# A change to a kernel

A Trainium2 kernel in raw Bass. Each change is traced through the code before it is run; then its result is given, and at the end why.

## The inputs

From the reference program:

~~~python
D_MODEL = 1024
BATCH = 1
SEQ = 256
DEPTH = 2
CHUNK = 64
HEAD_DIM = 64
ROPE_THETA = 10000.0
NORM_EPS = 1e-6
A_GROUPS = 4
A_WIDTH = A_GROUPS * HEAD_DIM
A_BLOCK = 128
B_Q_HEADS = 8
B_KV_HEADS = 2
B_WINDOW = 128
B_WIN_CHUNKS = B_WINDOW // CHUNK
C_HEADS = 4
C_LATENT = 128
C_IDX_HEADS = 4
C_IDX_DIM = 64
C_TOPK_MAX = 256
C_Q_BLOCK = 128
D_GROUPS = 4
D_GROUP_DIM = 64
D_WIDTH = D_GROUPS * D_GROUP_DIM
D_POOL_SIZES = (2, 4, 8, 16)
N_BRANCH = 4
FFN_HIDDEN = ((-(-8 * D_MODEL // 3) + 255) // 256) * 256
IN_SIZES = (
    2 * A_WIDTH,
    B_Q_HEADS * HEAD_DIM,
    B_KV_HEADS * HEAD_DIM,
    B_KV_HEADS * HEAD_DIM,
    C_HEADS * HEAD_DIM,
    C_LATENT,
    C_IDX_HEADS * C_IDX_DIM,
    C_IDX_DIM,
    C_IDX_HEADS,
    D_WIDTH,
    N_BRANCH * D_MODEL,
)
IN_WIDTH = int(sum(IN_SIZES))
kernel_name = 'hybrid_gated_streaming_block'
~~~

The reference program's inputs, by name, type and shape:

~~~text
x: float32 [1, 256, 1024]
positions: int32 [1, 256]
norm_mix: float32 [2, 1024]
w_in: float32 [2, 1024, 6340]
a_v_gain: float32 [2, 256]
a_w_spatial: float32 [2, 4, 128, 128]
a_b_spatial: float32 [2, 4, 128]
a_w_out: float32 [2, 256, 1024]
b_q_gain: float32 [2, 64]
b_k_gain: float32 [2, 64]
b_sinks: float32 [2, 8]
b_w_out: float32 [2, 512, 1024]
c_q_gain: float32 [2, 64]
c_k_gain: float32 [2, 64]
c_latent_gain: float32 [2, 128]
c_w_uk: float32 [2, 128, 64]
c_w_uv: float32 [2, 128, 64]
c_w_out: float32 [2, 256, 1024]
d_w_group: float32 [2, 4, 64, 64]
d_scale: float32 [2, 256]
d_w_out: float32 [2, 256, 1024]
w_o: float32 [2, 1024, 1024]
norm_ffn: float32 [2, 1024]
w_gate_up: float32 [2, 1024, 5632]
w_down: float32 [2, 2816, 1024]
~~~

## The kernel

This version passes the check below. Parts that the changes do not touch are left out, as marked.

~~~python
from contextlib import ExitStack
import numpy as np
import concourse.bass as bass
from concourse import mybir
F32 = mybir.dt.float32
F32R = mybir.dt.float32r
I32 = mybir.dt.int32
ALU = mybir.AluOpType
ACT = mybir.ActivationFunctionType
AX_X = mybir.AxisListType.X
P = 128
D_MODEL = 1024
SEQ = 256
DEPTH = 2
CHUNK = 64
HD = 64
# ... lines 17 to 21 left out
D_POOLS = (2, 4, 8, 16)
FFN = 2816
TB = SEQ // P
KT = D_MODEL // P
C_ZA, C_BQ, C_BK, C_BV, C_CQ, C_LAT, C_IQ, C_IK, C_IW, C_ZD, C_ZG = (
    0, 512, 1024, 1152, 1280, 1536, 1664, 1920, 1984, 1988, 2244)
IN_WIDTH = C_ZG + 4 * D_MODEL
N = 512
PIECES = 4
# ... lines 31 to 38 left out
PROJ = [("idx", C_LAT, C_ZD - C_LAT), ("kv", C_BK, N), ("bq", C_BQ, N), ("za", C_ZA, N), ("zd", C_ZD, 256)]
# ... lines 40 to 42 left out
def plan_units():
    units, first = [], {}
    def add(key, parts):
        first[key] = len(units)
        units.extend(parts)
    for j, (name, _, _) in enumerate(PROJ):
# ... lines 49 to 67 left out
UNITS, FIRST = plan_units()
NU = len(UNITS)
RING = 5
assert NU % RING == 0
SLOT = []
for kind, _, _, k in UNITS:
# ... lines 74 to 81 stand in the diff
def main_uses():
    uses, pair = [], 0
    def chunk(name):
        nonlocal pair
        for tb in range(TB):
            uses.append(((*name, tb), 2 * pair + tb))
        pair = 1 - pair
    for name, _, _ in PROJ:
        chunk(("proj", name))
# ... lines 91 to 113 left out
    for i, (_, _, tb) in enumerate(ATTN):
# ... lines 115 to 122 left out
        for tb in range(TB):
# ... lines 124 to 126 left out
def numbered(uses):
    per, at = [0] * 4, {}
    for name, bank in uses:
        at[name] = (bank, per[bank])
# ... lines 131 to 133 left out
MIX, MIX_PER = numbered(mixer_uses())
# ... lines 135 to 138 left out
POOL_ANGLES = POOL_IDENT + 1 + HD // 2
POOL_CONSTS = POOL_ANGLES + 2 + 2 * len(D_POOLS)
N_AVERAGES = 2 * len(D_POOLS) + sum(w - 1 for w in D_POOLS)
TWO_PI = (6.28125, 0.0019350051879882812, 3.019916050561733e-07)
ROUNDER = 1.5 * 2 ** 23
TURNS = (0.0, 0.25)
DVE_ANGLES = 8 + len(TURNS) + 2 + len(TWO_PI) + 2
DVE_CONSTS = DVE_ANGLES + 2 + 2 * len(D_POOLS)
# ... lines 147 to 149 left out
    def __init__(self, sem, per_layer, early=0):
        self.sem, self.per_layer, self.early = sem, per_layer, early
    def nth(self, l, n):
        return self.sem, l * self.per_layer + (n + self.early)
def trunk_kernel(nc, x, positions, norm_mix, w_in, a_v_gain, a_w_spatial, a_b_spatial, a_w_out,
# ... lines 155 to 158 left out
    with ExitStack() as ctx:
        def sb(name, shape, dt=F32):
            return ctx.enter_context(nc.sbuf_tensor(name, shape, dt))
        def sem(name):
            return ctx.enter_context(nc.semaphore(name))
        ring_at = -(-nc.sbuf_base // 32) * 32
        w_lo = sb("w_lo", [P, RING, PIECES, N], F32R)
        w_raw = nc.alloc_sbuf_tensor_at("w_raw", [P, RING, PIECES, N], F32, offset=ring_at)
        w_hi = sb("w_hi", [P, RING, PIECES, N], F32R)
        xs = sb("xs", [P, TB, D_MODEL])
        act_hi = sb("act_hi", [P, KT, SEQ], F32R)
        act_lo = sb("act_lo", [P, KT, SEQ], F32R)
        merged = sb("merged", [P, TB, D_MODEL])
        gates = sb("gates", [P, TB, 2, N])
# ... lines 173 to 178 left out
        rope_t = sb("rope_t", [P, 8, HD])
# ... lines 180 to 185 left out
        sq = sb("sq", [P, TB, N])
        junk = sb("junk", [P, 256])
        logits = sb("logits", [P, 4, SEQ])
        probs = sb("probs", [P, 4, SEQ])
# ... lines 190 to 197 left out
        pool_a = sb("pool_a", [P, 4, SEQ])
        pool_b = sb("pool_b", [P, 4, P])
# ... lines 200 to 211 left out
        minus_half = sb("minus_half", [P, 8])
        ident = sb("ident", [P, P])
# ... lines 214 to 216 left out
        act_spare = sb("act_spare", [P, 1])
        cos_t = sb("cos_t", [P, TB, 2, HD // 2])
        sin_t = sb("sin_t", [P, TB, 2, HD // 2])
        g_mix = sb("g_mix", [P, KT])
        g_ffn = sb("g_ffn", [P, KT])
# ... lines 222 to 230 left out
        big = ctx.enter_context(nc.psum_tensor("big", [P, 4, N], F32))
        mix = ctx.enter_context(nc.psum_tensor("mix", [P, 4, N], F32))
        early = []
        def signal(name, per_layer):
            return Signal(sem(name), per_layer)
        def signal_from_1(name, per_layer):
            early.append(Signal(sem(name), per_layer, 1))
            return early[-1]
        landed = [signal(f"landed{s}", 16 * sum(dmas_of(u) for u in UNITS[s::RING])) for s in range(RING)]
        gain_in = signal("gain_in", 16)
# ... lines 241 to 249 stand in the diff
        mix_full = [signal(f"mix_full{b}", MIX_PER[b]) for b in range(4)]
        mix_drained = [signal_from_1(f"mix_drained{b}", MIX_PER[b]) for b in range(4)]
        squares = {n: signal(f"squares_{n}", 1 if n[0] in "KQ" else 2) for n in NORMS}
        ms_ready = signal("ms_ready", len(NORMS))
        rstd_ready = signal("rstd_ready", len(NORMS))
        scales_ready = signal("scales_ready", 2)
        act_hi_ready = signal("act_hi_ready", 12)
        act_lo_ready = signal_from_1("act_lo_ready", 8)
# ... lines 258 to 276 left out
        const_pool = sem("const_pool")
        const_dve = sem("const_dve")
        averages = sem("averages")
        const_sin = sem("const_sin")
        stored = sem("stored")
        alone_dve, alone_pe, alone_sp, alone_act = (sem(f"alone_{e}") for e in ("dve", "pe", "sp", "act"))
        def main_bank(*use):
            return MAIN[use][0]
        def mix_bank(*use):
            return MIX[use][0]
# ... lines 287 to 292 left out
        def main_is_free(l, *use):
            bank, n = MAIN[use]
            return main_drained[bank].nth(l, n)
        def mix_is_full(l, *use):
            bank, n = MIX[use]
            return mix_full[bank].nth(l, n + 1)
        def mix_is_drained(l, *use):
            bank, n = MIX[use]
            return mix_drained[bank].nth(l, n + 1)
        def mix_is_free(l, *use):
            bank, n = MIX[use]
            return mix_drained[bank].nth(l, n)
# ... lines 305 to 314 stand in the diff
            return UNITS[u][2] if UNITS[u][0] == "in" else N
        def splits_in(l, slot):
            if slot >= SLOTS - 2:
                return [(l + 1, slot - SLOTS + 2)] if l + 1 < DEPTH else []
# ... lines 319 to 322 left out
        def arrived(u):
            return w_raw[:, u % RING, 0:unit_pieces(u), 0:unit_cols(u)]
        def high(u):
            return w_hi[:, u % RING, 0:unit_pieces(u), 0:unit_cols(u)]
        def low(u):
            return w_lo[:, u % RING, 0:unit_pieces(u), 0:unit_cols(u)]
        def tok(tb):
            return slice(tb * P, (tb + 1) * P)
# ... lines 331 to 336 left out
        def by4(bank):
            return bank.rearrange("p (k n) -> p k n", k=4)
        def over_tokens(col):
            return col.unsqueeze(2).to_broadcast([P, col.shape[1], P])
# ... lines 341 to 353 left out
        angle = logits[:, 0, 0:HD].rearrange("p (t k) -> p t k", t=TB)
        turns, reduced = (logits[:, r, 0:2 * HD].rearrange("p (a t k) -> p a t k", a=2, t=TB) for r in (1, 2))
        block = ctx.enter_context(nc.Block())
        @block.sync
# ... lines 358 to 364 stand in the diff
                s = u % RING
# ... lines 366 to 372 stand in the diff
                    sp.dma_start(dst.rearrange("p (k c) n -> p k (c n)", k=2),
                                 w_out[a][l].rearrange("(k p) n -> p k n", p=P)).then_inc(landed[s].sem, 16)
                elif kind == "half":
                    sp.dma_start(dst[:, 0:2], w_out[a][l, h * P:(h + 1) * P, :].rearrange("p (c n) -> p c n", c=2)
                                 ).then_inc(landed[s].sem, 16)
                elif kind == "out4":
                    sp.dma_start(dst, w_out[a][l, :, b * N:(b + 1) * N].rearrange("(k p) n -> p k n", p=P)
                                 ).then_inc(landed[s].sem, 16)
                elif kind == "wo":
                    sp.dma_start(dst, w_o[l, rows, a * N:(a + 1) * N].rearrange("(k p) n -> p k n", p=P)
                                 ).then_inc(landed[s].sem, 16)
                elif kind == "gu":
                    for half in range(2):
                        c0 = half * FFN + a * FC
                        sp.dma_start(dst[:, :, half * FC:(half + 1) * FC],
                                     w_gate_up[l, rows, c0:c0 + FC].rearrange("(k p) n -> p k n", p=P)
                                     ).then_inc(landed[s].sem, 16)
# ... lines 390 to 393 left out
            def load_gain(l):
                if l > 0:
                    sp.wait_ge(*act_lo_ready.nth(l - 1, 4))
                sp.dma_start(g_mix[:], norm_mix[l].rearrange("(k p) -> p k", p=P),
                             allow_slow_non_contiguous=True).then_inc(gain_in.sem, 16)
            def load_params(l):
                params = (
                    (g_ffn[:], norm_ffn[l].rearrange("(k p) -> p k", p=P)),
                    (g_lat[:], c_latent_gain[l].partition_broadcast(P)),
                    (g_head[:, 0], b_q_gain[l].partition_broadcast(P)),
                    (g_head[:, 1], b_k_gain[l].partition_broadcast(P)),
                    (g_head[:, 2], c_q_gain[l].partition_broadcast(P)),
                    (g_head[:, 3], c_k_gain[l].partition_broadcast(P)),
                    (w_sp[:], a_w_spatial[l].rearrange("g i j -> i g j")),
                    (w_ukv[:, 0], c_w_uk[l]),
                    (w_ukv[:, 1], c_w_uv[l]),
                    (g_v[:], a_v_gain[l].partition_broadcast(P)),
                    (sinks[:], b_sinks[l].partition_broadcast(P)),
                    (w_grp[:], d_w_group[l].rearrange("(a b) c d -> (b c) a d", b=2)),
                    (s_grp[:], d_scale[l].rearrange("(a p) -> p a", p=P)),
                    (b_sp[:], a_b_spatial[l].rearrange("g i -> i g")),
                )
# ... lines 416 to 429 stand in the diff
                for c in range(2):
                    sp.wait_ge(*main_drained[main_bank("dn", c, tb)].nth(DEPTH, 0))
                    cols = slice(c * N, (c + 1) * N)
                    sp.dma_start(out[0, tok(tb), cols], xs[:, tb, cols]).then_inc(stored, 16)
            sp.wait_ge(stored, 2 * TB * 16)
        @block.gpsimd
        def _(pool):
# ... lines 437 to 440 left out
            nc.gpsimd.memset(ident[:], 0.0).then_inc(const_pool, 1)
            pool.wait_ge(const_pool, 1)
            nc.gpsimd.affine_select(out=ident[:], in_=ident[:], compare_op=ALU.not_equal, fill=1.0, base=0,
                                    pattern=[[-1, P]], channel_multiplier=1).then_inc(const_pool, 1)
            nc.gpsimd.memset(minus_half[:], -0.5).then_inc(const_pool, 1)
            for k in range(HD // 2):
                f = float(np.float32(ROPE_THETA ** (-2.0 * k / HD)))
                nc.gpsimd.memset(inv_freq[:, k:k + 1], f).then_inc(const_pool, 1)
            done = POOL_ANGLES
            pool.wait_ge(averages, N_AVERAGES)
            for tile, width in ((pool_a, SEQ), (pool_b, P)):
                nc.gpsimd.affine_select(out=tile[:], in_=tile[:], compare_op=ALU.is_ge, fill=0.0, base=0,
                                        pattern=[[0, len(D_POOLS)], [1, width]], channel_multiplier=-1
                                        ).then_inc(const_pool, 1)
            done += 2
            pool.wait_ge(const_pool, done)
            for g, w in enumerate(D_POOLS):
                for tile, width in ((pool_a, SEQ), (pool_b, P)):
                    nc.gpsimd.affine_select(out=tile[:, g, :], in_=tile[:, g, :], compare_op=ALU.is_ge,
                                            fill=0.0, base=w - 1, pattern=[[-1, width]], channel_multiplier=1
                                            ).then_inc(const_pool, 1)
# ... lines 462 to 471 stand in the diff
                w = NORM_WIDTH[name]
# ... lines 473 to 492 stand in the diff
            def x_squares(l, name, tb):
                if name == "ffn":
                    for c in range(2):
                        act.wait_ge(*main_is_drained(l, "wo", c, tb))
                else:
# ... lines 498 to 507 stand in the diff
            def high_merged(l, tb):
                for h in range(2):
                    act.wait_ge(*mix_is_full(l, "mT", tb, h))
                    nc.scalar.activation(act_hi[:, 4 * h:4 * h + 4, tok(tb)],
                                         by4(mix[:, mix_bank("mT", tb, h), :]), ACT.Copy, scale=0.5
                                         ).then_inc(act_hi_ready.sem, 1)
            def project_out(l, name, tb):
# ... lines 515 to 518 left out
                act.wait_ge(*main_is_full(l, "proj", name, tb))
                if name == "idx":
                    if tb == 0:
                        act.wait_ge(*rstd_ready.nth(l, NORMS.index("mix") + 1))
# ... lines 523 to 575 left out
            def exps(l, i):
                _, _, tb = ATTN[i]
# ... lines 578 to 590 left out
            def steps(l, s):
# ... lines 592 to 642 left out
                if s == PE_AT["ydT"]:
                    for odd in range(2):
                        part = slice(HD * odd, HD * odd + HD)
# ... lines 646 to 664 left out
                for f in range(NF):
                    if s == EVICT_AT[f]:
                        for tb in range(TB):
                            act.wait_ge(*mix_is_full(l, "hid", f, tb))
                            nc.scalar.activation(y_h_hi[:, 2 * (f % 2):2 * (f % 2) + 2, tok(tb)],
                                                 mix[:, mix_bank("hid", f, tb), 0:FC].rearrange("p (k t) -> p k t", k=2),
                                                 ACT.Copy).then_inc(hid_hi.sem, 1)
                    if s == HID_AT[f]:
                        for tb in range(TB):
                            if f == 0 and tb == 0:
                                act.wait_ge(*scales_ready.nth(l, 2))
                            act.wait_ge(*mix_is_full(l, "gu", f, tb))
                            if f >= 2:
                                act.wait_ge(*mix_is_drained(l, "gu", f - 2, tb))
                            nc.scalar.activation(gates[:, tb, 0, FC * (f % 2):FC * (f % 2) + FC],
                                                 mix[:, mix_bank("gu", f, tb), 0:FC], ACT.Tanh,
# ... lines 681 to 698 stand in the diff
                        high_merged(l, 1)
                    if s == WO + 3:
                        x_squares(l, "ffn", 0)
                    if s == WO + 4:
                        high_gained(l, "h2T", 1)
                        x_squares(l, "ffn", 1)
                    for i in range(len(ATTN)):
                        if s == S_AT[i]:
                            exps(l, i)
                if l + 1 < DEPTH:
                    for tb in range(TB):
                        high_gained(l + 1, "hT", tb)
# ... lines 711 to 716 stand in the diff
            dve.wait_ge(averages, 2 * len(D_POOLS))
            for g, w in enumerate(D_POOLS):
                for t in range(w - 1):
                    nc.vector.memset(pool_a[:, g, t:t + 1], float(np.float32(1.0) / np.float32(t + 1))
                                     ).then_inc(averages, 1)
            H = P // 2
            nc.vector.memset(mask_b[:], 0.0).then_inc(const_dve, 1)
            dve.wait_ge(const_dve, 1)
            nc.vector.memset(mask_b[0:H, H:P], NEG).then_inc(const_dve, 1)
            nc.vector.memset(mask_b[0:H, P:P + CHUNK], NEG).then_inc(const_dve, 1)
            nc.vector.memset(mask_b[0:H, P + 3 * CHUNK:P + 4 * CHUNK], NEG).then_inc(const_dve, 1)
            nc.vector.memset(mask_b[H:P, P:P + 2 * CHUNK], NEG).then_inc(const_dve, 1)
            dve.wait_ge(pos_in, 16)
            nc.vector.tensor_copy(pos_f[:], pos_i[:]).then_inc(const_dve, 1)
            dve.wait_ge(const_dve, 6)
            dve.wait_ge(const_pool, POOL_ANGLES)
            for tb in range(TB):
                nc.vector.tensor_scalar(angle[:, tb, :], inv_freq[:], pos_f[:, tb:tb + 1], None, ALU.mult
                                        ).then_inc(const_dve, 1)
            dve.wait_ge(const_dve, 8)
            for k, turn in enumerate(TURNS):
                nc.vector.tensor_scalar(turns[:, k], angle, 1.0 / (2 * np.pi), turn, ALU.mult, ALU.add
                                        ).then_inc(const_dve, 1)
            done = 8 + len(TURNS)
            dve.wait_ge(const_dve, done)
            nc.vector.tensor_scalar(turns, turns, ROUNDER, None, ALU.add).then_inc(const_dve, 1)
# ... lines 743 to 778 stand in the diff
                count[0] += 1
# ... lines 780 to 805 stand in the diff
                    dve.wait_ge(*act_hi_ready.nth(l, 4 + 2 * tb + h + 1))
                    nc.vector.scalar_tensor_tensor(out=act_lo[:, 4 * h:4 * h + 4, tok(tb)], in0=by4(mix[:, bank, :]),
                                                   scalar=0.5, in1=act_hi[:, 4 * h:4 * h + 4, tok(tb)].bitcast(F32),
                                                   op0=ALU.mult, op1=ALU.subtract
                                                   ).then_inc(mix_drained[bank].sem, 1)
            def mean_square(l, name, src, width):
                nc.vector.tensor_scalar(ms[:, NORMS.index(name), 0:NORM_WIDTH[name]], src, 1.0 / width, EPS,
                                        ALU.mult, ALU.add).then_inc(ms_ready.sem, 1)
            def mean_of_sums(l, name, width):
                dve.wait_ge(*squares[name].nth(l, 2))
                mean_square(l, name, ss[:, NORMS.index(name), 0:2], width)
            def norm_factor(l, name):
                dve.wait_ge(*rstd_ready.nth(l, NORMS.index(name) + 1))
# ... lines 819 to 831 left out
            def norm_heads(l, name, tile, tb, gains):
# ... lines 833 to 836 left out
                for h0, h1, g in gains:
                    last = nc.vector.tensor_tensor(tile[:, tb, h0:h1], tile[:, tb, h0:h1],
                                                   g_head[:, g:g + 1, :].to_broadcast([P, h1 - h0, HD]), ALU.mult)
                step(l, last)
            def rope(l, kind, tile, out_tile, tb, heads, places, last):
                v = tile[:, tb, 0:heads]
                half = HD // 2
# ... lines 844 to 849 left out
                for n, (h0, h1, copies, at) in enumerate(places):
                    for k in range(copies):
                        dst = out_tile[:, tb, at + k:at + k + copies * (h1 - h0 - 1) + 1:copies, :]
# ... lines 853 to 947 left out
            def merge(l, b, c, tb):
                bank = main_bank("out", b, c, tb)
                dst = merged[:, tb, c * N:(c + 1) * N]
# ... lines 951 to 962 left out
            def add_residual(l, *use):
                _, c, tb = use
                bank = main_bank(*use)
                dst = xs[:, tb, c * N:(c + 1) * N]
# ... lines 967 to 979 left out
            def hidden_low(l, f, tb):
# ... lines 981 to 983 left out
                nc.vector.tensor_tensor(y_h_lo[:, k, tok(tb)], mix[:, bank, 0:FC].rearrange("p (k t) -> p k t", k=2),
                                        y_h_hi[:, k, tok(tb)].bitcast(F32), ALU.subtract
                                        ).then_inc(mix_drained[bank].sem, 1)
            def steps(l, s):
# ... lines 988 to 994 left out
                    scales(l, "mix", 0)
                for tb in range(TB):
                    if s == 2 + tb:
                        dve.wait_ge(*main_is_drained(l, "proj", "idx", tb))
# ... lines 999 to 1004 stand in the diff
                        ins = nc.vector.scalar_tensor_tensor(out=lat[:, tb, :], in0=lat[:, tb, :], scalar=r[:, tb:tb + 1],
                                                             in1=g_lat[:], op0=ALU.mult, op1=ALU.mult)
                    ins.then_inc(lat_normed.sem, 1)
                if s == PE_AT["wT"] + 1:
# ... lines 1009 to 1046 left out
                if s == PE_AT["ydT"]:
                    dve.wait_ge(*y_hi.nth(l, 2))
                    for odd in range(2):
                        part = slice(HD * odd, HD * odd + HD)
# ... lines 1051 to 1093 left out
                    if s == HID_AT[f]:
                        for tb in range(TB):
                            hidden(l, f, tb)
            for l in range(DEPTH):
# ... lines 1098 to 1108 stand in the diff
                            merge(l, "A", c, 0)
                    if s > 1:
# ... lines 1111 to 1116 stand in the diff
                        merged_low(l, 1)
                    for b in ("A", "D"):
                        if s == AT["out", b]:
                            for tb in range(1 if b == "A" else 0, TB):
                                for c in range(2):
# ... lines 1122 to 1134 left out
        def _(pe):
            def segment(l, use, parts, tb, hi, lo, releases, first=True, last=True, needs=()):
                bank = main_bank(*use) if use in MAIN else None
                if bank is not None:
                    dst, full = big[:, bank, :], main_full[bank].sem
                    if first:
                        pe.wait_ge(*main_is_free(l, *use))
                else:
                    bank = mix_bank(*use)
                    dst, full = mix[:, bank, :], mix_full[bank].sem
                    if first:
                        pe.wait_ge(*mix_is_free(l, *use))
                seen = set()
# ... lines 1148 to 1160 stand in the diff
                    end = last and n == len(parts) - 1
                    ins = nc.tensor.matmul(dst[:, 0:w], xh, wh, start=first and n == 0, stop=False)
                    if n == 0 and -1 in releases:
                        ins.then_inc(place_free.sem, 1)
                    nc.tensor.matmul(dst[:, 0:w], xh, wl, start=False, stop=False)
                    ins = nc.tensor.matmul(dst[:, 0:w], xl, wh, start=False, stop=end)
                    if end:
# ... lines 1168 to 1173 stand in the diff
                src = merged if stage == "mT" else xs
                for h in range(2):
                    bank = mix_bank(stage, tb, h)
                    if stage == "mT":
                        pe.wait_ge(*main_is_drained(l, "out", BRANCHES[-1], h, tb))
                    elif stage == "h2T":
                        pe.wait_ge(*main_is_drained(l, "wo", h, tb))
                    else:
                        pe.wait_ge(*main_drained[main_bank("dn", h, tb)].nth(l, 0))
                    pe.wait_ge(*mix_is_free(l, stage, tb, h))
# ... lines 1184 to 1199 left out
            def scores(l, uses, tb, q_pair, k_pair):
                for odd in range(2):
                    use = (*uses, odd)
                    bank = mix_bank(*use)
                    half = slice(HD * odd, HD * odd + HD)
# ... lines 1205 to 1209 left out
            def attention(l, s):
# ... lines 1211 to 1226 left out
                for i, (m, kv, tb) in enumerate(ATTN):
                    if s == T_AT[i]:
                        pe.wait_ge(*probs_ready.nth(l, i + 1))
                        for k in range(tb + 1):
                            bank = mix_bank("T", i, k)
                            pe.wait_ge(*mix_is_free(l, "T", i, k))
                            for h in range(4):
                                ins = nc.tensor.transpose(mix[:, bank, h * P:(h + 1) * P],
                                                          probs[:, h, k * P:(k + 1) * P], ident[:])
                            ins.then_inc(mix_full[bank].sem, 1)
# ... lines 1237 to 1242 stand in the diff
                    ins.then_inc(mix_full[bank].sem, 1)
                if s == PE_AT["latT"]:
                    bank = mix_bank("latT")
                    pe.wait_ge(*lat_normed.nth(l, 1))
# ... lines 1247 to 1286 left out
                if s == PE_AT["mixed"]:
# ... lines 1288 to 1292 left out
                    for g in range(4):
                        part = slice(HD * (g % 2), HD * (g % 2) + HD)
# ... lines 1295 to 1309 left out
                if s == PE_AT["ydT"]:
                    pe.wait_ge(*mix_is_drained(l, "mixed"))
                    for odd in range(2):
                        part = slice(HD * odd, HD * odd + HD)
                        bank = mix_bank("ydT", odd)
                        pe.wait_ge(*mix_is_free(l, "ydT", odd)).then_inc(alone_pe, 1)
                        for a in range(2):
                            ins = nc.tensor.matmul(mix[part, bank, a * SEQ:(a + 1) * SEQ], w_grp[part, a, :],
                                                   mixed[part, a, :], start=True, stop=True)
                        ins.then_inc(mix_full[bank].sem, 1)
                attention(l, s)
            def chunk(l, use, unit, tb, carried):
# ... lines 1322 to 1331 stand in the diff
                    segment(l, ("proj", PROJ[0][0], block), [(h, piece, 4 * h + piece) for piece in range(PIECES)],
                            block, act_hi, act_lo, releases, first=h == 0, last=h == 1)
                if l == 0:
# ... lines 1335 to 1341 stand in the diff
                    project_first(l, 1, 1)
                else:
                    project_first(l, 0, 0)
                    turn(l, "hT", 1)
                    steps(l, 0)
                    project_first(l, 0, 1)
# ... lines 1348 to 1355 left out
                for b in BRANCHES:
                    for c in range(2):
                        unit = FIRST["gate", b, c]
# ... lines 1359 to 1362 left out
                    if OUT_K[b] == 2:
                        unit = FIRST["out", b]
                        halves = UNITS[unit][0] == "half"
# ... lines 1366 to 1380 left out
                    else:
                        for c in range(2):
                            unit = FIRST["out", b, c]
# ... lines 1384 to 1401 left out
                def gate_up(l, f, tb, halves=(0, 1)):
                    unit = FIRST["gu", f]
# ... lines 1404 to 1422 left out
                def down(l, f, blocks=range(TB)):
                    unit = FIRST["dn", f]
# ... lines 1425 to 1472 left out
~~~

## The check

Each version is built for the chip and then run in the instruction-level simulator with its race detector on. The run must end, and the outputs must be finite and agree with the reference within bounds. A version can fail by a data race, a semaphore race, a deadlock, NaN or inf, wrong values, a read of memory that it has not written, or a refusal by the build. The simulator fills memory that was never written with NaN and refuses most reads of bytes that still belong to an earlier tile.

## Change 1, to the kernel above

~~~diff
--- before.py
+++ after.py
@@ -74,8 +74,7 @@
     SLOT.append(SLOT[-1] if kind == "half" and k == 1 else len(set(SLOT)))
 AT = {key: SLOT[u] for key, u in FIRST.items()}
 SLOTS = SLOT[-1] + 1
-SHARED = 1
-FIRST_BY_DVE = list(range(SHARED, NU))
+HALVED = 2
 def dmas_of(unit):
     return 2 if unit[0] == "gu" else 1
 ATTN = [("B", 0, 0), ("B", 0, 1), ("B", 1, 0), ("B", 1, 1), ("C", 0, 0), ("C", 0, 1)]
@@ -241,9 +240,10 @@
         params_in = signal("params_in", 16 * N_PARAMS)
         x_in = [sem(f"x_in{tb}") for tb in range(TB)]
         pos_in = sem("pos_in")
-        hi_ready = signal("hi_ready", NU)
-        lo_by_dve = sem("lo_by_dve")
-        lo_by_pool = sem("lo_by_pool")
+        hi_ready = sem("hi_ready")
+        lo_ready = sem("lo_ready")
+        first_in = sem("first_in")
+        warm_in = sem("warm_in")
         place_free = signal("place_free", NU)
         main_full = [signal(f"main_full{b}", MAIN_PER[b]) for b in range(4)]
         main_drained = [signal_from_1(f"main_drained{b}", MAIN_PER[b]) for b in range(4)]
@@ -305,10 +305,18 @@
         def unit_landed(l, u):
             s = u % RING
             return landed[s].nth(l, 16 * sum(dmas_of(q) for q in UNITS[s:u + 1:RING]))
-        def low_part(l, u):
-            if l == 0:
-                return (lo_by_pool, u + 2) if u <= SHARED else (lo_by_dve, FIRST_BY_DVE.index(u) + 1)
-            return lo_by_dve, len(FIRST_BY_DVE) + (l - 1) * NU + u + 1
+        def parts_split(l, u, half=1):
+            n = l * NU + u + 1
+            return n + min(n, HALVED) - (1 - half)
+        def high_part(l, u, half=1):
+            return hi_ready, parts_split(l, u, half)
+        def low_part(l, u, half=1):
+            return lo_ready, parts_split(l, u, half)
+        def gained_low(l, stage, tb, h):
+            n = 2 * h + tb if (l, stage) == (0, "hT") else 2 * tb + h
+            return act_lo_ready.nth(l, (0 if stage == "hT" else 4) + n + 1)
+        def halves_of(l, u):
+            return [(0, 0, 2), (1, 2, 4)] if l * NU + u < HALVED else [(1, 0, unit_pieces(u))]
         def unit_pieces(u):
             return PIECES // 2 if UNITS[u][0] == "half" else PIECES
         def unit_cols(u):
@@ -358,7 +366,7 @@
         def _(sp):
             sp.dma_start(pos_i[:], positions[0].rearrange("(t p) -> p t", p=P),
                          allow_slow_non_contiguous=True).then_inc(pos_in, 16)
-            for tb in range(TB):
+            def load_tokens(tb):
                 sp.dma_start(xs[:, tb], x[0, tok(tb)]).then_inc(x_in[tb], 16)
             def load_unit(l, u):
                 kind, a, b, h = UNITS[u]
@@ -366,7 +374,13 @@
                 sp.wait_ge(*place_free.nth(l, u + 1)).then_inc(alone_sp, 1)
                 rows = slice(h * PIECES * P, (h + 1) * PIECES * P)
                 dst = w_raw[:, s]
-                if kind == "in":
+                if (l, u) == (0, 0):
+                    for half, k in ((0, slice(0, 2)), (1, slice(2, 4))):
+                        sp.dma_start(dst[:, k, 0:b], w_in[l, rows, a:a + b].rearrange("(k p) n -> p k n", p=P)[:, k]
+                                     ).then_inc(first_in if half == 0 else landed[s].sem, 16)
+                        if half == 0:
+                            load_tokens(1)
+                elif kind == "in":
                     sp.dma_start(dst[:, :, 0:b], w_in[l, rows, a:a + b].rearrange("(k p) n -> p k n", p=P)
                                  ).then_inc(landed[s].sem, 16)
                 elif kind == "out2":
@@ -416,14 +430,17 @@
                 assert len(params) == N_PARAMS
                 for dst, src in params:
                     sp.dma_start(dst, src, allow_slow_non_contiguous=True).then_inc(params_in.sem, 16)
+            load_tokens(0)
+            load_gain(0)
             for l in range(DEPTH):
-                if l == 0:
-                    load_gain(0)
                 load_unit(l, 0)
                 load_unit(l, 1)
-                load_params(l)
+                if l > 0:
+                    load_params(l)
                 for u in range(2, NU):
                     load_unit(l, u)
+                    if l == 0 and u == 2:
+                        load_params(0)
                     if u == FIRST["gate", "A", 1] and l + 1 < DEPTH:
                         load_gain(l + 1)
             for tb in range(TB):
@@ -462,10 +479,6 @@
             done += 2 * len(D_POOLS)
             pool.wait_ge(const_pool, done)
             assert done == POOL_CONSTS
-            def split_first(u, a, b):
-                pool.wait_ge(*hi_ready.nth(0, u + 1))
-                nc.gpsimd.tensor_tensor(low(u)[:, a:b], arrived(u)[:, a:b], high(u)[:, a:b].bitcast(F32),
-                                        ALU.subtract).then_inc(lo_by_pool, 1)
             def power(l, name):
                 i = NORMS.index(name)
                 pool.wait_ge(*ms_ready.nth(l, i + 1))
@@ -473,20 +486,20 @@
                 nc.gpsimd.tensor_tensor(rstd[:, i, 0:w], ms[:, i, 0:w], minus_half[:, 0:w], ALU.pow
                                         ).then_inc(rstd_ready.sem, 1)
             for l in range(DEPTH):
-                if l == 0:
-                    split_first(0, 0, 2)
-                    split_first(0, 2, 4)
-                    split_first(SHARED, 0, 2)
                 for name in NORMS:
                     power(l, name)
         @block.scalar
         def _(act):
-            act.wait_ge(const_dve, DVE_ANGLES)
-            nc.scalar.activation(sin_t[:, :, 1, :], reduced[:, 0], ACT.Sin).then_inc(const_sin, 1)
-            nc.scalar.activation(cos_t[:, :, 0, :], reduced[:, 1], ACT.Sin).then_inc(const_sin, 1)
-            def split(l, u):
-                act.wait_ge(*unit_landed(l, u))
-                nc.scalar.activation(high(u), arrived(u), ACT.Copy).then_inc(hi_ready.sem, 1)
+            def tables():
+                act.wait_ge(const_dve, DVE_ANGLES)
+                nc.scalar.activation(sin_t[:, :, 1, :], reduced[:, 0], ACT.Sin).then_inc(const_sin, 1)
+                nc.scalar.activation(cos_t[:, :, 0, :], reduced[:, 1], ACT.Sin).then_inc(const_sin, 1)
+                nc.scalar.activation(act_spare[:], minus_half[:, 0:1], ACT.Exp).then_inc(alone_act, 1)
+            def split(l, u, only=None):
+                for half, a, b in halves_of(l, u):
+                    if only in (None, half):
+                        act.wait_ge(*((first_in, 16) if half == 0 and u == 0 else unit_landed(l, u)))
+                        nc.scalar.activation(high(u)[:, a:b], arrived(u)[:, a:b], ACT.Copy).then_inc(hi_ready, 1)
             def sum_squares(name, col, src, dst):
                 nc.scalar.activation(dst, src, ACT.Square, accum_out=ss[:, NORMS.index(name), col:col + 1]
                                      ).then_inc(squares[name].sem, 1)
@@ -498,10 +511,10 @@
                     act.wait_ge(x_in[tb], 16)
                     for c in range(2):
                         act.wait_ge(*main_drained[main_bank("dn", c, tb)].nth(l, 0))
-                spare = (logits, probs)[tb]
-                sum_squares(name, tb, xs[:, tb, :], spare[:].rearrange("p h k -> p (h k)"))
-            def high_gained(l, stage, tb):
-                for h in range(2):
+                spare = gates[:, tb] if (l, name) == (0, "mix") else (logits, probs)[tb][:]
+                sum_squares(name, tb, xs[:, tb, :], spare.rearrange("p h k -> p (h k)"))
+            def high_gained(l, stage, tb, halves=range(2)):
+                for h in halves:
                     act.wait_ge(*mix_is_drained(l, stage, tb, h))
                     nc.scalar.activation(act_hi[:, 4 * h:4 * h + 4, tok(tb)], by4(sq[:, h, :]), ACT.Copy
                                          ).then_inc(act_hi_ready.sem, 1)
@@ -681,18 +694,22 @@
                                                  scale=rs_half[:, 1, tb:tb + 1]).then_inc(ffn_tanh.sem, 1)
             for l in range(DEPTH):
                 if l == 0:
-                    nc.scalar.activation(act_spare[:], minus_half[:, 0:1], ACT.Exp).then_inc(alone_act, 1)
-                    split(0, 0)
+                    split(0, 0, 0)
                     high_gained(0, "hT", 0)
-                    split(0, 1)
-                    high_gained(0, "hT", 1)
-                    x_squares(0, "mix", 0)
-                    x_squares(0, "mix", 1)
+                    split(0, 0, 1)
+                    high_gained(0, "hT", 1, [0])
+                    split(0, 1, 0)
+                    high_gained(0, "hT", 1, [1])
+                    split(0, 1, 1)
                 for s in range(SLOTS):
                     if s in STEPS_FIRST:
                         steps(l, s)
                     for ahead in splits_in(l, s):
                         split(*ahead)
+                    if (l, s) == (0, 0):
+                        x_squares(0, "mix", 0)
+                        x_squares(0, "mix", 1)
+                        tables()
                     if s not in STEPS_FIRST:
                         steps(l, s)
                     if s == WO:
@@ -711,6 +728,7 @@
                         x_squares(l + 1, "mix", tb)
         @block.vector
         def _(dve):
+            nc.vector.memset(rope_t[:], 0.0).then_inc(warm_in, 1)
             for g, w in enumerate(D_POOLS):
                 nc.vector.memset(pool_a[:, g, :], 1.0 / w).then_inc(averages, 1)
                 nc.vector.memset(pool_b[:, g, :], 1.0 / w).then_inc(averages, 1)
@@ -743,36 +761,40 @@
             dve.wait_ge(const_dve, done + 1)
             nc.vector.tensor_scalar(turns, turns, ROUNDER, None, ALU.subtract).then_inc(const_dve, 1)
             dve.wait_ge(const_dve, done + 2)
-            done += 2
-            at = angle.rearrange("p t k -> p (t k)").unsqueeze(1).to_broadcast([P, len(TURNS), TB * HD // 2])
-            flat = [b.rearrange("p a t k -> p a (t k)") for b in (turns, reduced)]
-            for part in TWO_PI:
-                nc.vector.scalar_tensor_tensor(out=flat[1], in0=flat[0], scalar=-part, in1=at,
-                                               op0=ALU.mult, op1=ALU.add).then_inc(const_dve, 1)
-                done += 1
-                dve.wait_ge(const_dve, done)
-                at = flat[1]
-            for k, turn in enumerate(TURNS):
-                if turn:
-                    nc.vector.tensor_scalar(reduced[:, k], reduced[:, k], float(np.float32(turn * 2 * np.pi)), None,
-                                            ALU.add).then_inc(const_dve, 1)
+            def angles_reduced():
+                done = 8 + len(TURNS) + 2
+                at = angle.rearrange("p t k -> p (t k)").unsqueeze(1).to_broadcast([P, len(TURNS), TB * HD // 2])
+                flat = [b.rearrange("p a t k -> p a (t k)") for b in (turns, reduced)]
+                for part in TWO_PI:
+                    nc.vector.scalar_tensor_tensor(out=flat[1], in0=flat[0], scalar=-part, in1=at,
+                                                   op0=ALU.mult, op1=ALU.add).then_inc(const_dve, 1)
                     done += 1
                     dve.wait_ge(const_dve, done)
-            nc.vector.tensor_scalar(reduced, reduced, 3.1415925, -3.1415925, ALU.min, ALU.max
-                                    ).then_inc(const_dve, 1)
-            done += 1
-            assert done == DVE_ANGLES
-            dve.wait_ge(const_sin, 2)
-            nc.vector.tensor_scalar(sin_t[:, :, 0, :], sin_t[:, :, 1, :], -1.0, None, ALU.mult
-                                    ).then_inc(const_dve, 1)
-            nc.vector.tensor_copy(cos_t[:, :, 1, :], cos_t[:, :, 0, :]).then_inc(const_dve, 1)
-            dve.wait_ge(const_pool, POOL_CONSTS)
-            for g in range(len(D_POOLS)):
-                nc.vector.tensor_tensor(pool_a[:, g, 0:P], pool_a[:, g, 0:P], ident[:], ALU.subtract
+                    at = flat[1]
+                for k, turn in enumerate(TURNS):
+                    if turn:
+                        nc.vector.tensor_scalar(reduced[:, k], reduced[:, k], float(np.float32(turn * 2 * np.pi)), None,
+                                                ALU.add).then_inc(const_dve, 1)
+                        done += 1
+                        dve.wait_ge(const_dve, done)
+                nc.vector.tensor_scalar(reduced, reduced, 3.1415925, -3.1415925, ALU.min, ALU.max
                                         ).then_inc(const_dve, 1)
-                nc.vector.tensor_tensor(pool_b[:, g, :], pool_b[:, g, :], ident[:], ALU.subtract
+                done += 1
+                assert done == DVE_ANGLES
+            def tables_completed():
+                dve.wait_ge(const_sin, 2)
+                nc.vector.tensor_scalar(sin_t[:, :, 0, :], sin_t[:, :, 1, :], -1.0, None, ALU.mult
                                         ).then_inc(const_dve, 1)
-            dve.wait_ge(const_dve, DVE_CONSTS)
+                nc.vector.tensor_copy(cos_t[:, :, 1, :], cos_t[:, :, 0, :]).then_inc(const_dve, 1)
+                dve.wait_ge(const_dve, DVE_ANGLES + 2)
+            def averages_centred():
+                dve.wait_ge(const_pool, POOL_CONSTS)
+                for g in range(len(D_POOLS)):
+                    nc.vector.tensor_tensor(pool_a[:, g, 0:P], pool_a[:, g, 0:P], ident[:], ALU.subtract
+                                            ).then_inc(const_dve, 1)
+                    nc.vector.tensor_tensor(pool_b[:, g, :], pool_b[:, g, :], ident[:], ALU.subtract
+                                            ).then_inc(const_dve, 1)
+                dve.wait_ge(const_dve, DVE_CONSTS)
             count = [0]
             def step(l, ins, alone=False):
                 ins.then_inc(dve_step.sem, 1)
@@ -780,26 +802,31 @@
                 w = dve.wait_ge(*dve_step.nth(l, count[0]))
                 if alone:
                     w.then_inc(alone_dve, 1)
-            def split(l, u):
-                a = 2 if (l, u) == (0, SHARED) else 0
-                dve.wait_ge(*hi_ready.nth(l, u + 1))
-                nc.vector.tensor_tensor(low(u)[:, a:], arrived(u)[:, a:], high(u)[:, a:].bitcast(F32), ALU.subtract
-                                        ).then_inc(lo_by_dve, 1)
+            def split(l, u, only=None):
+                for half, a, b in halves_of(l, u):
+                    if only in (None, half):
+                        dve.wait_ge(*high_part(l, u, half))
+                        nc.vector.tensor_tensor(low(u)[:, a:b], arrived(u)[:, a:b], high(u)[:, a:b].bitcast(F32),
+                                                ALU.subtract).then_inc(lo_ready, 1)
+            def gain_half(l, stage, tb, h):
+                gain = g_mix if stage == "hT" else g_ffn
+                dve.wait_ge(*mix_is_full(l, stage, tb, h))
+                if tb == 1:
+                    dve.wait_ge(*gained_low(l, stage, 0, h))
+                bank = mix_bank(stage, tb, h)
+                nc.vector.tensor_tensor(by4(sq[:, h, :]), by4(mix[:, bank, :]),
+                                        over_tokens(gain[:, 4 * h:4 * h + 4]), ALU.mult
+                                        ).then_inc(mix_drained[bank].sem, 1)
+            def gain_low(l, stage, tb, h):
+                dve.wait_ge(*act_hi_ready.nth(l, (0 if stage == "hT" else 8) + 2 * tb + h + 1))
+                nc.vector.tensor_tensor(act_lo[:, 4 * h:4 * h + 4, tok(tb)], by4(sq[:, h, :]),
+                                        act_hi[:, 4 * h:4 * h + 4, tok(tb)].bitcast(F32), ALU.subtract
+                                        ).then_inc(act_lo_ready.sem, 1)
             def gained(l, stage, tb):
-                gain, base = (g_mix, 0) if stage == "hT" else (g_ffn, 4)
                 for h in range(2):
-                    dve.wait_ge(*mix_is_full(l, stage, tb, h))
-                    if tb == 1:
-                        dve.wait_ge(*act_lo_ready.nth(l, base + h + 1))
-                    bank = mix_bank(stage, tb, h)
-                    nc.vector.tensor_tensor(by4(sq[:, h, :]), by4(mix[:, bank, :]),
-                                            over_tokens(gain[:, 4 * h:4 * h + 4]), ALU.mult
-                                            ).then_inc(mix_drained[bank].sem, 1)
+                    gain_half(l, stage, tb, h)
                 for h in range(2):
-                    dve.wait_ge(*act_hi_ready.nth(l, (0 if stage == "hT" else 8) + 2 * tb + h + 1))
-                    nc.vector.tensor_tensor(act_lo[:, 4 * h:4 * h + 4, tok(tb)], by4(sq[:, h, :]),
-                                            act_hi[:, 4 * h:4 * h + 4, tok(tb)].bitcast(F32), ALU.subtract
-                                            ).then_inc(act_lo_ready.sem, 1)
+                    gain_low(l, stage, tb, h)
             def merged_low(l, tb):
                 for h in range(2):
                     bank = mix_bank("mT", tb, h)
@@ -999,6 +1026,7 @@
                         rope(l, "I", heads_a, roped_a, tb, 5, [(0, 4, 1, 0), (4, 5, 2, 4)], tb == 1)
                 if s == 2:
                     mean_of_sums(l, "lat", P)
+                    dve.wait_ge(*params_in.nth(l, params_in.per_layer))
                 if s == 3:
                     r = norm_factor(l, "lat")
                     for tb in range(TB):
@@ -1098,11 +1126,21 @@
                 count[0] = merges[0] = 0
                 if l == 0:
                     dve.wait_ge(*gain_in.nth(0, 16))
-                    gained(0, "hT", 0)
-                    gained(0, "hT", 1)
-                    split(0, SHARED)
-                mean_of_sums(l, "mix", D_MODEL)
-                dve.wait_ge(*params_in.nth(l, params_in.per_layer))
+                    gain_half(0, "hT", 0, 0)
+                    gain_half(0, "hT", 0, 1)
+                    split(0, 0, 0)
+                    gain_low(0, "hT", 0, 0)
+                    gain_half(0, "hT", 1, 0)
+                    split(0, 0, 1)
+                    gain_low(0, "hT", 1, 0)
+                    gain_low(0, "hT", 0, 1)
+                    gain_half(0, "hT", 1, 1)
+                    split(0, 1, 0)
+                    gain_low(0, "hT", 1, 1)
+                    split(0, 1, 1)
+                    angles_reduced()
+                else:
+                    mean_of_sums(l, "mix", D_MODEL)
                 for s in range(SLOTS):
                     if s == AT["out", "A"]:
                         for c in range(2):
@@ -1111,6 +1149,11 @@
                         steps(l, s)
                     for ahead in splits_in(l, s):
                         split(*ahead)
+                    if (l, s) == (0, 0):
+                        mean_of_sums(0, "mix", D_MODEL)
+                        tables_completed()
+                    if (l, s) == (0, 11):
+                        averages_centred()
                     if s <= 1:
                         steps(l, s)
                     if s == WO:
@@ -1148,13 +1191,10 @@
                 for n, (u, piece, k) in enumerate(parts):
                     if n in needs:
                         pe.wait_ge(*needs[n])
-                    if (l, u, piece) == (0, SHARED, 2):
-                        pe.wait_ge(lo_by_dve, 1)
-                    if (l, u, piece) == (0, 0, 0):
-                        pe.wait_ge(lo_by_pool, 1)
-                    elif u not in seen and not (l == 0 and u == 0 and piece < 2):
-                        pe.wait_ge(*low_part(l, u))
-                        seen.add(u)
+                    half = [h for h, a, b in halves_of(l, u) if a <= piece < b][0]
+                    if (u, half) not in seen:
+                        pe.wait_ge(*low_part(l, u, half))
+                        seen.add((u, half))
                     w = unit_cols(u)
                     xh, xl = hi[:, k, tok(tb)], lo[:, k, tok(tb)]
                     wh, wl = w_hi[:, u % RING, piece, 0:w], w_lo[:, u % RING, piece, 0:w]
@@ -1168,6 +1208,24 @@
                         ins.then_inc(full, 1)
                     elif n in releases:
                         ins.then_inc(place_free.sem, 1)
+            def first_segment():
+                bank = main_bank("proj", PROJ[0][0], 0)
+                dst = big[:, bank, 0:unit_cols(0)]
+                pe.wait_ge(*main_is_free(0, "proj", PROJ[0][0], 0))
+                for half, a, b in halves_of(0, 0):
+                    pe.wait_ge(*high_part(0, 0, half))
+                    pe.wait_ge(*act_hi_ready.nth(0, 1))
+                    for k in range(a, b):
+                        nc.tensor.matmul(dst, act_hi[:, k, tok(0)], w_hi[:, 0, k, 0:unit_cols(0)],
+                                         start=k == 0, stop=False)
+                    pe.wait_ge(*low_part(0, 0, half))
+                    for k in range(a, b):
+                        nc.tensor.matmul(dst, act_hi[:, k, tok(0)], w_lo[:, 0, k, 0:unit_cols(0)],
+                                         start=False, stop=False)
+                    pe.wait_ge(*gained_low(0, "hT", 0, 0))
+                    for k in range(a, b):
+                        nc.tensor.matmul(dst, act_lo[:, k, tok(0)], w_hi[:, 0, k, 0:unit_cols(0)],
+                                         start=False, stop=False)
             def turn(l, stage, tb):
                 if stage == "hT":
                     pe.wait_ge(x_in[tb], 16)
@@ -1237,6 +1295,7 @@
             def steps(l, s):
                 if s == PE_AT["wT"]:
                     bank = mix_bank("wT")
+                    pe.wait_ge(*params_in.nth(l, params_in.per_layer))
                     pe.wait_ge(*mix_is_free(l, "wT"))
                     for g in range(A_GROUPS):
                         ins = nc.tensor.transpose(mix[:, bank, g * P:(g + 1) * P], w_sp[:, g, :], ident[:])
@@ -1322,10 +1381,14 @@
                 parts = [(unit + h, piece, 4 * h + piece) for h in range(2) for piece in range(PIECES)]
                 segment(l, (*use, tb), parts, tb, act_hi, act_lo,
                         ({-1} if tb == 0 and carried else set()) | ({PIECES - 1} if tb == 1 else set()))
+            pe.wait_ge(warm_in, 1)
+            zeros = rope_t[:].rearrange("p h d -> p (h d)")
+            for _ in range(4):
+                nc.tensor.matmul(big[:, 3, 0:SEQ], zeros[:, 0:P], zeros[:, 0:SEQ], start=True, stop=True)
             pe.wait_ge(const_pool, POOL_IDENT)
             for l in range(DEPTH):
                 def project_first(l, block, h):
-                    pe.wait_ge(*act_lo_ready.nth(l, 2 * block + h + 1))
+                    pe.wait_ge(*gained_low(l, "hT", block, h))
                     releases = {PIECES - 1} if (h, block) == (0, 1) else set()
                     if l > 0 and (h, block) == (0, 0):
                         releases = {-1}
@@ -1335,7 +1398,7 @@
                     turn(l, "hT", 0)
                     turn(l, "hT", 1)
                     steps(l, 0)
-                    project_first(l, 0, 0)
+                    first_segment()
                     project_first(l, 1, 0)
                     steps(l, 1)
                     project_first(l, 0, 1)
~~~

### Trace

1. The diff in order.
- Constants: `SHARED` and `FIRST_BY_DVE` go, `HALVED = 2` arrives.
- Semaphores: `hi_ready`, `lo_ready`, `first_in`, `warm_in` become plain; `lo_by_dve` and `lo_by_pool` go.
- Helpers: `parts_split`, `high_part`, `low_part`, `gained_low`, `halves_of`.
- SP: unit 0 of layer 0 is loaded by two DMAs with the second token block between; gain moves first, layer-0 params after unit 2.
- Pool: its three low splits go.
- ACT: Sin and Exp move into `tables()`, splits take halves, the squares move into slot 0 with `gates` as spare.
- DVE: a memset of `rope_t`; three constant sections become functions; the layer-0 opening is interleaved; the params wait moves to `s == 2`.
- PE: half-aware waits, `first_segment`, a params wait before `wT`, four warm matmuls into `big` bank 3.

2. Do the new counters match the increments? `parts_split(0,0,0)` is 1+1-1 = 1 and half 1 gives 2. Unit 1 gives 3 and 4. Unit 2 gives 3+2 = 5, and layer 1 unit 0 gives NU+3. ACT issues `split(0,0,0)`, `(0,0,1)`, `(0,1,0)`, `(0,1,1)`, four increments, then one per unit. DVE goes in the same order on `lo_ready`. No wait names an off-by-one value.

3. Are both DMAs of unit 0 waited for? Half 0 increments `first_in` by 16, half 1 `landed[0]` by 16. `dmas_of` counts one DMA for that unit, so `unit_landed(0,0)` is 16, met by half 1 alone. ACT uses `(first_in, 16) if half == 0 and u == 0`; unit 1 half 0 uses its own `landed`. In layer 1, `halves_of` yields half 1 only, so `first_in` is not consulted. Each semaphore has one DMA in flight here, as the Trainium skill's DMA page asks when it warns that partial counts do not tell which bytes landed.

4. `w_raw` is placed at `ring_at`, measured just before `w_lo` is allocated, so low overwrites raw. Could DVE overwrite raw that ACT still reads? DVE's half `[a:b]` waits `high_part` of that half, incremented by the ACT copy of exactly those pieces. The other half is other bytes. Closed by `dve.wait_ge(*high_part(l, u, half))`.

5. Does the interleaved opening deadlock? Run by hand.
- DVE does gain_half(0,0), (0,1); it needs only the PE transposes and `gain_in`.
- ACT does split half 0 (hi=1), then `high_gained(0,"hT",0)` (act_hi 1, 2), then split half 1 (hi=2).
- DVE does split half 0, gain_low(0,0) needing act_hi 1, gain_half(1,0), then split half 1.
- ACT does `high_gained(1,[0])` (act_hi 3), then unit 1 half 0 (hi=3).
- DVE does gain_low(1,0) needing 3, gain_low(0,1) needing 2, gain_half(1,1), split unit 1 half 0 needing hi 3.
- ACT does `high_gained(1,[1])` (act_hi 4), then the last half (hi=4); DVE's last two follow.
Every wait is met by an instruction already issuable, so no cycle forms.

6. `sq[:, h]` is reused for block 1. gain_half(1,h) waits `gained_low(l, stage, 0, h)`. The low order is (0,0), (1,0), (0,1), (1,1), and 2h+tb+1 gives 1, 2, 3, 4. That low waited for the ACT read of the same `sq`, so both readers are done. In the other cases `2 * tb + h` matches `gained`. `act_lo_ready` starts from 1 and `nth` adds the early count.

7. `first_segment`: bank 0, free wait present. `start=k==0` is true once, in the first high loop, and the rest accumulate in order. `act_hi` needs count 1 (block 0, h 0: k 0..3), `w_hi` the half, `act_lo` `gained_low(0,"hT",0,0)`; all waited. The replaced call had `last=False` and empty releases for l=0, so no `main_full` or `place_free` increment is lost. `project_first(1, 0)` still releases unit 0.

8. In `segment`, could `[...][0]` find nothing? Units under `HALVED` cover pieces 0..3; others cover `unit_pieces`. A piece outside would lack any written weights. The layer-0 block-0 h=1 call sees unit 1, whose halves are waited at pieces 0 and 2.

9. Warm matmuls: fp32 `rope_t` is 8*64 = 512 columns, stationary 128, moving 256, output 256 fp32 inside bank 3. `warm_in` orders them behind the memset. Does a later user of bank 3 collide? `main_uses` gives idx banks 0, 1 and kv 2, 3, so PE itself writes bank 3 next, opening with `start`. The Trainium skill's PSUM page says matmuls complete in program order, so the writes are ordered. Can DVE's rope overwrite `rope_t` too soon? It follows `main_is_drained(l, "proj", "idx", tb)`, which follows later matmuls.

10. Why `gates` as spare? `angle`, `turns` and `reduced` sit in `logits` and are now live at the squares. `gates[:, tb]` is [128, 2, 512], flattened to 1024 like `xs[:, tb, :]`. Its next ACT write, a gate, is many slots on. Is that same-engine overwrite ordered? The square increments `squares`, DVE and Pool carry it to `rstd_ready`, and ACT waits that in the idx eviction.

11. Slot 0: ACT splits, squares, then `tables()` waits `DVE_ANGLES`, which DVE reaches in `angles_reduced()` before its loop. DVE's `tables_completed` waits `const_sin` 2 after `mean_of_sums`, whose squares ACT issued earlier. ACT's `steps(0, 0)` may hold a wait that would stall; its lines are partly left out. The idx output, though, needs unit 1's pass, which PE issues after `steps(l, 1)`. `minus_half` for the Exp follows through DVE's `const_pool` wait. `const_dve` keeps its order: angles, +2, then 8 to `DVE_CONSTS`. Rope at slot 2 is on DVE after `DVE_ANGLES + 2`.

12. Params: DVE waits at slot 2, before `g_lat` in slot 3 and, as far as printed, the head gains. PE gains its own wait before reading `w_sp`. SP issues them after unit 2 with five ring places, so nothing blocks them. ACT's readers in left-out lines cannot be checked.

13. `averages_centred()` now runs in slot 11, after DVE's `steps(0, 11)`. Who orders PE's read of `pool_a` and `pool_b` behind it? The reading block is `PE_AT["mixed"]`, with its waits in left-out lines 1288 to 1292 and its slot unseen. zd is the last projection, occupying slots 8 and 9 by two units each, so its evicted data comes at about slot 10. A race here is possible if the mixing follows a DVE event earlier than that call; no printed line shows it.

14. Weighing: every printed hand-off closes. The riskiest access is PE's read of the averaging tables after the move to slot 11; next is the moved params wait. The riskiest new printed access, the in-place low halves, is closed by `dve.wait_ge(*high_part(l, u, half))`. The forecast is a pass, with a race on the pool tables as the residual.

Verdict before the run: it passes the check (chance of passing: 77 in 100).

### Result

The version passed the check. It also gave the right result on a Trainium2 chip.

## Why change 1 passed

A near version failed with a semaphore race:

~~~text
SemaphoreRace: Activation (I-528) waits for semaphore $100 landed0 >= 16, which can be met by SP (I-57) (incremented it to 16) and also by SP (I-59) (incremented it to 32): on hardware the wait may pass after either.
~~~

From that version to this one:

~~~diff
--- before.py
+++ after.py
@@ -77,5 +77,5 @@
 HALVED = 2
 def dmas_of(unit):
-    return 2 if unit[0] == "gu" or unit == UNITS[0] else 1
+    return 2 if unit[0] == "gu" else 1
 ATTN = [("B", 0, 0), ("B", 0, 1), ("B", 1, 0), ("B", 1, 1), ("C", 0, 0), ("C", 0, 1)]
 def main_uses():
@@ -243,4 +243,5 @@
         hi_ready = sem("hi_ready")
         lo_ready = sem("lo_ready")
+        first_in = sem("first_in")
         warm_in = sem("warm_in")
         place_free = signal("place_free", NU)
@@ -305,6 +306,4 @@
             s = u % RING
             return landed[s].nth(l, 16 * sum(dmas_of(q) for q in UNITS[s:u + 1:RING]))
-        def first_pieces_landed(l):
-            return landed[0].nth(l, 16)
         def parts_split(l, u, half=1):
             n = l * NU + u + 1
@@ -376,10 +375,9 @@
                 rows = slice(h * PIECES * P, (h + 1) * PIECES * P)
                 dst = w_raw[:, s]
-                if u == 0:
-                    for half in range(2):
-                        k = slice(2 * half, 2 * half + 2)
+                if (l, u) == (0, 0):
+                    for half, k in ((0, slice(0, 2)), (1, slice(2, 4))):
                         sp.dma_start(dst[:, k, 0:b], w_in[l, rows, a:a + b].rearrange("(k p) n -> p k n", p=P)[:, k]
-                                     ).then_inc(landed[s].sem, 16)
-                        if l == 0 and half == 0:
+                                     ).then_inc(first_in if half == 0 else landed[s].sem, 16)
+                        if half == 0:
                             load_tokens(1)
                 elif kind == "in":
@@ -501,5 +499,5 @@
                 for half, a, b in halves_of(l, u):
                     if only in (None, half):
-                        act.wait_ge(*(first_pieces_landed(l) if half == 0 and u == 0 else unit_landed(l, u)))
+                        act.wait_ge(*((first_in, 16) if half == 0 and u == 0 else unit_landed(l, u)))
                         nc.scalar.activation(high(u)[:, a:b], arrived(u)[:, a:b], ACT.Copy).then_inc(hi_ready, 1)
             def sum_squares(name, col, src, dst):
~~~

The easiest place to break is the two-part load of unit 0 in layer 0. Both DMAs come from SP and fill different pieces of one slot, and ACT now wants pieces 0..1 before pieces 2..3 have arrived. The line that keeps it right is `).then_inc(first_in if half == 0 else landed[s].sem, 16)`: each half has its own semaphore, so `(first_in, 16)` can be met only by the first half. `dmas_of` still counts one DMA for the unit, so `unit_landed(0, 0)` is 16, met by the second half alone.

The near version sent both halves to `landed[s].sem` and waited for 16 through `first_pieces_landed`. Its message names this: Activation I-528 waits for landed0 >= 16, which SP I-57 (to 16) and SP I-59 (to 32) can both meet. The deciding rule is behind the message: a wait must not be satisfiable by an increment that it did not count, unless that increment is ordered after the wait or after the increments that it counted; here the second half's increment is ordered after neither. The Trainium skill's DMA page gives the chip reason: DMAs finish on independent engines, and two in flight on one semaphore can fill the count with partial completions, so 16 does not prove the first half landed. Stale pieces on a chip from the near version: not run. This version did run correctly on a chip.

The trace in hindsight. The forecast was right. Step 3 decided it: `first_in` and `landed[0]` each take one increment of 16 for unit 0, and the recount agrees. The recounts in steps 2, 5, 6 and 7 also hold. Step 1 is wrong in one clause, which does not affect the verdict: the gain does not move first. `load_gain(0)` still follows the positions and `load_tokens(0)`; it was already ahead of unit 0 and now also goes ahead of the second token block. Steps 10 to 13 rested in part on left-out lines: the next write of `gates`, `steps(0, 0)` on ACT, ACT's readers of the parameters, and PE's waits before it reads `pool_a` and `pool_b`. The pass, with the race detector on, settles in the simulator the possible stall in step 11 and the possible race in step 13; it does not show which left-out line orders them.

To carry over. When one load is split into two DMAs so that a consumer can start on the first part, check that the early wait has a semaphore which the second DMA does not increment, or increments only in an order after the wait or after the first DMA's increments, and that the full-load count still matches the increments left on the old one.
